# A change to a kernel

A Trainium2 kernel in raw Bass. Each change is traced through the code before it is run; then its result is given, and at the end why.

## The inputs

From the reference program:

~~~python
D_MODEL = 1024
BATCH = 1
SEQ = 1024
DEPTH = 1
DEC_BATCH = 8
DEC_SEQ = 1
PAST_LEN = 1024
PAGE_SIZE = 128
DIL_GROUPS = ((128, 1), (512, 4), (2048, 16))
N_GROUPS = len(DIL_GROUPS)
HEADS_PER_GROUP = 4
ATT_HEADS = N_GROUPS * HEADS_PER_GROUP
ATT_HEAD_DIM = 64
ATT_WIDTH = ATT_HEADS * ATT_HEAD_DIM
ATT_OUT_WIDTH = HEADS_PER_GROUP * ATT_HEAD_DIM
ALIBI_EXP = 8.0
DN_HEADS = 4
DN_HEAD_DIM = 128
DN_WIDTH = DN_HEADS * DN_HEAD_DIM
DN_CONV = 4
DN_CHUNK = 64
DT_MIN = 1e-3
DT_MAX = 1e-1
D_FF = 2816
FFN_CONV = 3
DEEPNORM_ALPHA = (2 * DEPTH) ** 0.25
DEEPNORM_BETA = (8 * DEPTH) ** -0.25
LN_EPS = 1e-5
RMS_EPS = 1e-6
OFF_DN_QKV = 3 * ATT_WIDTH
OFF_DN_Z = OFF_DN_QKV + 3 * DN_WIDTH
OFF_DN_BETA = OFF_DN_Z + DN_WIDTH
OFF_DN_A = OFF_DN_BETA + DN_HEADS
OFF_GATE = OFF_DN_A + DN_HEADS
IN_WIDTH = OFF_GATE + 2 * D_MODEL
kernel_name = 'hybrid_dilated_attn_gated_deltanet_convffn_deepnorm_step'
~~~

The reference program's inputs, by name, type and shape:

~~~text
x_prompt: float32 [1, 1024, 1024]
x_sample: float32 [8, 1, 1024]
cache_kv_w128: float32 [1, 8, 128, 2, 4, 64]
cache_kv_w512: float32 [1, 8, 512, 2, 4, 64]
cache_kv_w2048: float32 [1, 8, 1024, 2, 4, 64]
state_dn_conv: float32 [1, 8, 3, 1536]
state_dn_S: float32 [1, 8, 4, 128, 128]
state_ffn_conv: float32 [1, 8, 2, 2816]
w_in: float32 [1, 1024, 6408]
w_dn_conv: float32 [1, 4, 1536]
dn_a_log: float32 [1, 4]
dn_dt_bias: float32 [1, 4]
dn_onorm_w: float32 [1, 128]
w_att_out: float32 [1, 256, 1024]
w_dn_out: float32 [1, 512, 1024]
w_o: float32 [1, 1024, 1024]
ln1_g: float32 [1, 1024]
ln1_b: float32 [1, 1024]
w_up: float32 [1, 1024, 5632]
w_ffn_conv: float32 [1, 3, 2816]
b_ffn_conv: float32 [1, 2816]
w_down: float32 [1, 2816, 1024]
ln2_g: float32 [1, 1024]
ln2_b: float32 [1, 1024]
~~~

## The kernel

This version passes the check below. Parts that the changes do not touch are left out, as marked.

~~~python
import numpy as np
import concourse.bass as bass
from concourse import mybir
from collections import namedtuple
from contextlib import ExitStack
F32 = mybir.dt.float32
F32R = mybir.dt.float32r
ALU = mybir.AluOpType
ACT = mybir.ActivationFunctionType
AX = mybir.AxisListType
P = 128
D_MODEL, SEQ, SAMPLES = 1024, 1024, 8
# ... lines 13 to 18 left out
THIRDS = 3
TW = TOK // THIRDS
KT = D_MODEL // P
FT = D_FF // P
# ... lines 23 to 51 left out
U_MIX = U_BRANCH + KT
U_FFN = U_MIX + KT
# ... lines 54 to 56 left out
LAST_USED = 3 * (U_FFN - U_BRANCH + len(PIECES) * KT)
PLAIN = 2
QUADS = FT - PLAIN
U_DOWN = U_FFN + 2 * PLAIN
U_LAST = U_DOWN + (len(PIECES) - 1) * KT
U_QUAD = U_LAST + KT
UNITS = U_QUAD + 2 * QUADS
TH, TQ = TOK // 2, TOK // 4
KH = KT // 2
PRODUCTS = 7
EVICTS = 7
# ... lines 68 to 73 left out
def third(j):
    return slice(j * TW, (j + 1) * TW)
def build(nc, I, O):
    ctx = ExitStack()
    with ctx:
        def sem(name):
            return ctx.enter_context(nc.semaphore(name))
# ... lines 81 to 94 left out
        wh = held(ctx, "wh", [P, 2, KT * P], F32R)
        wl = held(ctx, "wl", [P, 2, KT * P], F32R)
# ... lines 97 to 181 left out
        with late:
# ... lines 183 to 186 left out
            with ExitStack() as zone:
                wsum = held(zone, "wsum", [P, 4, KH * P])
                qh, ql = (held(zone, n, [P, PRODUCTS - 4, KH * P], F32R) for n in ("qh", "ql"))
                p1, u2 = (held(zone, n, [P, 2, TQ]) for n in ("p1", "u2"))
# ... lines 191 to 206 left out
        U = ctx.enter_context(nc.psum_tensor("U", [P, 3, 512], F32))
        B34 = ctx.enter_context(nc.psum_tensor("B34", [P, 2, 512], F32))
        B56 = ctx.enter_context(nc.psum_tensor("B56", [P, 2, 512], F32))
# ... lines 210 to 216 left out
        w_hi, w_lo = sem("w_hi"), sem("w_lo")
        slice_done = sem("slice_done")
# ... lines 219 to 253 left out
        front_done = sem("front_done")
# ... lines 255 to 271 left out
        p_done = Later(front_done, TILES)
        q_high, p1_taken, s_high = (Later(s, TILES) for s in (kd_ready, vp_ready, qs_taken))
        hid_high, hid_low_dve = (Later(s, TILES + 1) for s in (of_high, of_ready))
        q_low, first_low, hid_low_pool = Later(k_rooted, TILES), Later(o_rooted, TILES), Later(rs_ready, 2)
        s_sum, s_low_dve, w_sum, evicted, q_step = (
# ... lines 277 to 280 left out
        def since(eng, s, n):
            eng.wait_ge(s.sem, n + s.spent)
# ... lines 283 to 341 left out
        LO, HI = slice(0, HB), slice(HB, P)
        QUARTER = [slice(n * QB, (n + 1) * QB) for n in range(4)]
        def quarter_blocks(which=range(4)):
            for h in range(DN_H):
                for n in which:
                    yield h, n, QUARTER[n], slice(h * QB, (h + 1) * QB)
# ... lines 348 to 379 left out
        def mix_weights(f):
            if f < 2:
                return by_k(wh[:, f, :]), by_k(wl[:, f, :])
# ... lines 383 to 388 left out
                for f in range(KT):
                    yield j, f, j * KT + f
        LAST_PAIRS = {13: ((0, 0),), 14: ((0, 1),), 16: ((0, 2), (0, 3)), 19: ((1, 0),), 20: ((1, 1),), 21: ((1, 2),)}
        LAST_AFFINE = {14: ((0, 0),), 15: ((0, 1),), 17: ((0, 2), (0, 3)), 20: ((1, 0),), 21: ((1, 1),), 22: ((1, 2),)}
        LN_CENTRED = (PAIRS, THIRDS * PAIRS + PAIRS)
        LAST_SUMS = {5: (0, 1), 6: (2, 3), 7: (4, 5), 8: (6, 7), 15: (14, 15), 16: (), 22: (21, 22), 23: (23,)}
        SUMMED = {}
        for s in range(5, 3 * KT):
            for n in LAST_SUMS.get(s, (s - 1,)):
                SUMMED[n] = s
        def two(q):
            return slice(2 * q, 2 * q + 2)
        LN_BANKS = ((B34[:, 0, :], B34[:, 1, :]), (B56[:, 0, :], B56[:, 1, :]), (B34[:, 0, :], B34[:, 1, :]))
        OPEN_A, OPEN_B = (U[:, 0, 0:TW], U[:, 2, 0:TW], U[:, 0, 0:TW]), (U[:, 1, 0:TW], B7[:, 0:TW], U[:, 2, 0:TW])
        def pieces():
            f0, u0, before = 0, U_DOWN, 3 * (U_FFN - U_BRANCH)
            for n, x in zip(PIECES, ((xh, xl), (hh, hl), (xh, xl))):
                yield n, f0, u0, before, x
                f0, u0, before = f0 + n, u0 + KT, before + 3 * KT
        def windows(eng, loop):
            yield 0
            with eng.Fori(0, loop) as i:
                yield i + 1
        FINAL = QUADS - 1
        BANK_X, BANK_Y, BANK_Z = B34[:, :, 0:TQ], B56[:, :, 0:TQ], U[:, 0:2, 0:TQ]
        flat = lambda t: t.rearrange("p k t -> p (k t)")
        fp = lambda t: t.bitcast(F32)
        halves = (slice(0, TH), slice(TH, TOK))
        ks_of = (slice(0, KH), slice(KH, KT))
        def block_of(t, r, c):
# ... lines 419 to 435 stand in the diff
            if isinstance(w, int) and w == 0:
# ... lines 437 to 443 stand in the diff
            sp.dma_start(stage[:, 0, :], I["wu"][0]).then_inc(w_in[0], 16)
            for i, (a, b) in enumerate(X_PIECES):
                sp.dma_start(xraw[:, a:b, :], I["xT"][:, a:b, :]).then_inc(x_in[i], 16)
            sp.dma_start(stage[:, 1, :], I["wu"][1]).then_inc(w_in[1], 16)
            def load(u, par):
                sp.wait_ge(w_lo, u - 1)
                sp.dma_start(stage[:, par, :], I["wu"][bass.ds(u, 1)].squeeze(0)).then_inc(w_in[par], 16)
            sp.dma_start(O["dnrows"], I["dnrows"][:, 1:3, :]).then_inc(shifted, 16)
            sp.dma_start(O["ffnrows"], I["ffnrows"][:, 1:2, :]).then_inc(shifted, 16)
            for u, par, _ in bulk(sp):
                load(u + 2, par)
            def next_bias(g):
                sp.wait_ge(biased, g * BLOCKS)
                sp.dma_start(bias[:], I["bias"][g]).then_inc(bias_in, 16)
                if g == 2:
                    sp.wait_ge(taken, ALL_QKV)
                    for grp in range(GROUPS):
                        keep = min(DIL[grp][0], SEQ)
                        sp.dma_start(O[f"kv{grp}"], qkv[:, GT[grp] + 2:GT[grp] + 6, SEQ - keep:TOK]).then_inc(
                            kv_stored, 16)
            def rows_out(f, n):
                sp.wait_ge(conv_out, f + 2)
                sp.dma_start(dn_scr[bass.ds(f, 1), :, 0:n].squeeze(0), thb[:, 0:n]).then_inc(conv_stored, 16)
            def turned_out(f, par):
                sp.wait_ge(rows_turned, f + 1)
                for q in range(4):
                    dst = tok_scr[bass.ds(f, 1)].squeeze(0).rearrange("(n t) (q e) -> q t n e", t=QB, e=QB)[q]
                    sp.dma_start(dst, pre[QUARTER[q], par, 3:3 + SEQ].rearrange("t (n e) -> t n e", e=QB)).then_inc(
                        turned_stored[par], 16)
            def cached(n, dst, sems):
# ... lines 474 to 477 left out
            for b, par, g, n, prev, kind in blocks_of(sp, next_bias):
# ... lines 479 to 498 left out
                elif g == 1:
# ... lines 500 to 601 left out
                sp.wait_ge(used, f * 3 + 3)
                gates_of(f + 2, par)
                x_of(f, 1)
            for f in range(KT - 2, KT):
                load(f + (U_BRANCH + 2), f % 2)
            x_of(KT - 2, 2)
            sp.wait_ge(state_stored, 16 * (1 + DN_H))
            sp.dma_start(fstate[:], I["fstate"]).then_inc(fstate_in, 16)
            for u, par, _ in pairs(sp, U_MIX + 2, U_FFN - U_MIX):
                load(u, par)
            half = PAST[2] // 2
            parts = ((2, 0, half), (2, half, PAST[2] - 1), (1, 0, PAST[1] - 1), (0, 0, PAST[0] - 1))
            def shift_out(n):
                g, a, b = parts[n % len(parts)]
                x = n // len(parts)
                sp.dma_start(O[f"shift{g}"][x:x + 1, a:b], I[f"cache{g}"][x:x + 1, 1 + a:1 + b, :]).then_inc(shifted, 16)
            def quad_load(w):
                for c in range(2):
                    sp.dma_start(stage[:, c, :], I["wu"][U_QUAD + 2 * w + c]).then_inc(quad_in.sem, 16)
            def hidden_out(F):
                sp.wait_ge(f_prod, (F + 2) * THIRDS)
                sp.dma_start(hid_scr[F], cc[:]).then_inc(hid_out.sem, 16)
            def hidden_in(n, f0, dst):
                sp.dma_start(dst, hid_scr[f0:f0 + dst.shape[1]].rearrange("f p t -> p f t")).then_inc(hid_in[n].sem, 16)
            def res_in(n, a, b):
                sp.dma_start(acc[:, a:b, :], res_scr[:, a:b, :]).then_inc(res_back[n].sem, 16)
            load(U_FFN + 2, 0)
            load(U_FFN + 3, 1)
            sp.wait_ge(ln_aff, THIRDS * PAIRS)
            sp.dma_start(res_scr, acc[:]).then_inc(res_saved.sem, 16)
            hidden_out(0)
# ... lines 633 to 656 stand in the diff
            hidden_in(4, PIECES[0], hf[:])
            load(U_DOWN + 3, 1)
            hidden_out(FT - 1)
            res_in(2, 4, KT)
            for u, par, _ in pairs(sp, U_DOWN + 4, KT - 2):
                load(u, par)
            sp.wait_ge(slice_done, 3 * (U_DOWN + KT))
            since(sp, hid_out, 16 * FT)
            hidden_in(5, FT - PIECES[-1], xf[:, 0:PIECES[-1], :])
            for u, par, _ in pairs(sp, U_DOWN + KT + 2, U_LAST - U_DOWN - KT - 2):
                load(u, par)
            for u in range(U_LAST, U_LAST + 3):
                sp.wait_ge(w_lo, u - 1)
                sp.dma_start(stage[:, u % 2, 0:PIECES[-1] * P], I["wu"][u][:, 0:PIECES[-1] * P]).then_inc(w_in[u % 2], 16)
            sp.wait_ge(slice_done, 3 * U_LAST)
            for n, a, b in ((0, 0, 2), (1, 2, 4), (2, 4, 5)):
                sp.dma_start(dws[:, a:b, :], I["wu"][U_LAST + 3 + a:U_LAST + 3 + b, :, 0:PIECES[-1] * P].rearrange(
                    "u p c -> p u c")).then_inc(last_in[n], 16)
            sp.dma_start(O["ffnconv"], ftails[:]).then_inc(ftail_stored, 16)
            for j in range(THIRDS):
                for q in range(PAIRS):
                    sp.wait_ge(ln_aff, (THIRDS + j) * PAIRS + q + 1)
                    sp.dma_start(O["y"][:, two(q), third(j)], acc[:, two(q), third(j)]).then_inc(y_stored, 16)
            sp.wait_ge(y_stored, 16 * THIRDS * PAIRS)
            sp.wait_ge(ftail_stored, 16)
            sp.wait_ge(shifted, 16 * (2 + 4 * SAMPLES))
        @block.gpsimd
        def _(pool):
            def low(u, par):
                pool.wait_ge(w_hi, u + 1)
                nc.gpsimd.tensor_tensor(wl[:, par, :], stage[:, par, :], wh[:, par, :].bitcast(F32),
                                        ALU.subtract).then_inc(w_lo, 1)
# ... lines 689 to 699 left out
            for u, par, _ in pairs(pool, 0, U_GATE):
                low(u, par)
            pool.wait_ge(half_set, 1)
            low(U_GATE, 0)
            low(U_GATE + 1, 1)
            low(U_GATE + 2, 0)
            low(U_GATE + 3, 1)
            low(U_GATE + EARLY, 0)
            for i, u, units in tiles():
                if i < TILES:
                    norm_root(i)
                for x in range(units):
                    low(u + (x + 1), (u + x + 1) % 2)
                if i > 0:
                    out_root(i - 1)
            for u in range(U_BRANCH - BESIDE_SAMPLES, U_BRANCH):
                low(u + 1, (u + 1) % 2)
# ... lines 717 to 727 left out
            for u, par, _ in pairs(pool, U_BRANCH + 1, U_MIX - U_BRANCH):
                low(u, 1 - par)
            low(U_MIX + 1, 1)
            for f in range(2, KT):
                a, b = mix_weights(f)
                pool.wait_ge(w_hi, U_MIX + f + 1)
                nc.gpsimd.tensor_tensor(b, by_k(stage[:, f % 2, :]), a.bitcast(F32), ALU.subtract).then_inc(w_lo, 1)
            root(0, 0)
            root(0, 1)
            low(U_FFN, 0)
            low(U_FFN + 1, 1)
            for q in range(PAIRS):
                h_lows(0, q)
            h_lows(1, 0)
            h_lows(1, 1)
            root(0, 2)
            for j, q in ((1, 2), (1, 3), (2, 0), (2, 1), (2, 2), (2, 3)):
                h_lows(j, q)
            low(U_FFN + 2, 0)
            low(U_FFN + 3, 1)
            def quad_low(w, p):
                since(pool, q_high, w * PRODUCTS + (p + 1))
                h, l = place(p)
                nc.gpsimd.tensor_tensor(l, SOURCE[p][0], fp(h), ALU.subtract).then_inc(q_low.sem, 1)
            def hidden_low(n, xs, k):
                since(pool, hid_high, n + 1)
                h, l, full = (t[:, k, :] for t in xs)
                nc.gpsimd.tensor_tensor(l, full, fp(h), ALU.subtract).then_inc(hid_low_pool.sem, 1)
            for w in windows(pool, FINAL - 1):
                for p in range(PRODUCTS):
                    quad_low(w + 1, p)
# ... lines 759 to 767 stand in the diff
                low(U_DOWN + KT + 2 + f, f % 2)
            for u in range(U_LAST + 1, U_QUAD):
                n = u - U_LAST - 1
                pool.wait_ge(w_hi, u + 1)
                src = stage[:, u % 2, 0:PIECES[-1] * P] if n < 2 else dws[:, n - 2, :]
                nc.gpsimd.tensor_tensor(dwl[:, n, :], src, dwh[:, n, :].bitcast(F32), ALU.subtract).then_inc(w_lo, 1)
            for j in range(THIRDS):
                root(1, j)
        @block.tensor
        def _(pe):
            def products(dst, par, j, ks, x=None, first=True, last=True):
                hi, lo = x or (xh, xl)
                for n, (k, xk) in enumerate(ks):
                    w = slice(k * P, (k + 1) * P)
                    for m, (a, b) in enumerate(((wh, hi), (wl, hi), (wh, lo))):
                        ins = nc.tensor.matmul(dst, a[:, par, w], b[:, xk, third(j)],
                                               start=first and n == 0 and m == 0,
                                               stop=last and n == len(ks) - 1 and m == 2)
                return ins
            def slice_start(u, par, j, n=KT):
                after(pe, taken, u * 3 + (j - 2))
                pe.wait_ge(w_lo, u + 1)
                return products(U[:, j, 0:TW], par, j, [(k, k) for k in range(n)], last=n == KT)
            def slice_rest(par, j, n):
                products(U[:, j, 0:TW], par, j, [(k, k) for k in range(n, KT)], first=False).then_inc(slice_done, 1)
            def unit_slice(u, par, j):
                slice_start(u, par, j).then_inc(slice_done, 1)
            ba_bank = (B34[0:16, 0, 0:TW], B34[0:16, 1, 0:TW], B56[0:16, 0, 0:TW])
            for k in range(KT):
                w = slice(k * P, (k + 1) * P)
                first, last = k == 0, k == KT - 1
                pe.wait_ge(x_hi, k + 1)
                for j in range(THIRDS):
                    nc.tensor.matmul(U[:, j, 0:TW], wh[:, 0, w], xh[:, k, third(j)], start=first, stop=False)
# ... lines 802 to 806 left out
                for j in range(THIRDS):
                    nc.tensor.matmul(U[:, j, 0:TW], wl[:, 0, w], xh[:, k, third(j)], start=False, stop=False)
# ... lines 809 to 813 left out
                for j in range(THIRDS):
                    ins = nc.tensor.matmul(U[:, j, 0:TW], wh[:, 0, w], xl[:, k, third(j)], start=False, stop=last)
                    if last:
                        ins.then_inc(slice_done, 1)
# ... lines 818 to 831 left out
            for b, par, g, n, prev, kind in blocks_of(pe):
# ... lines 833 to 837 left out
                for h in range(HPG):
                    hp, j = h % 2, h // 2
                    rows = slice(64 * hp, 64 * hp + 64)
# ... lines 841 to 872 left out
            def quarter(u, par, j, c):
                if c == 0:
                    pe.wait_ge(taken, u * 3 + (j - 2))
                for m in range(4 * c, 4 * c + 4):
                    a, x = ((wh, xh), (wl, xh), (wh, xl))[m % 3]
# ... lines 878 to 880 left out
                if c == 5:
                    ins.then_inc(slice_done, 1)
# ... lines 883 to 942 left out
            heads = [(h, slice(h * P, (h + 1) * P)) for h in range(DN_H)]
# ... lines 944 to 976 left out
            for i, u, units in tiles():
# ... lines 978 to 1002 left out
                for lv in range(LEVELS):
# ... lines 1004 to 1012 left out
                    elif lv == LEVELS - 2:
# ... lines 1014 to 1043 left out
                    elif lv == LEVELS - 2:
# ... lines 1045 to 1106 left out
            def branch(f, par, skip_wait):
                u = f + U_BRANCH
                pe.wait_ge(w_lo, u + 1)
                for j in range(THIRDS):
# ... lines 1111 to 1113 left out
                    products(dbank[j][:, 0:TW], par, j, [(k, k) for k in range(2, 6)], (oh, ol)).then_inc(slice_done, 1)
# ... lines 1115 to 1138 left out
            def from_used(u, par, j, n, parts, ks):
                pe.wait_ge(used, n)
                pe.wait_ge(w_lo, u + 1)
                products(U[:, j, 0:TW], par, j, ks, parts).then_inc(slice_done, 1)
# ... lines 1143 to 1150 left out
            for f, j, s in mix_slices():
                pe.wait_ge(used, MIX_USED + s - 2)
                pe.wait_ge(w_lo, U_MIX + f + 1)
                if s < 2:
                    mix_products(f, j, s, range(KT - 1), last=False)
                    if s == 1:
                        for t in (0, 1):
                            pe.wait_ge(m_low, 3 * KT - 2 + t)
                            mix_products(0, t, t, (KT - 1,), first=False).then_inc(slice_done, 1)
# ... lines 1160 to 1169 left out
                ins.then_inc(slice_done, 1)
            def ffn_slice(dst, par, j, ks, first=True, last=True):
                ins = products(dst, par, j, all_k[ks], (hh, hl), first, last)
                if last:
                    ins.then_inc(slice_done, 1)
            def first_tile():
                pe.wait_ge(w_lo, U_FFN + 1)
                for j in range(THIRDS):
# ... lines 1178 to 1181 left out
                    for q in range(PAIRS):
                        pe.wait_ge(h_low, j * PAIRS + q + 1)
                        ffn_slice(OPEN_A[j], 0, j, slice(2 * q, 2 * q + 2), q == 0, q == PAIRS - 1)
                        if j == 0 and q == 1:
                            ln_stats(0, 2)
                    if j == 0:
                        pe.wait_ge(w_lo, U_FFN + 2)
                        pe.wait_ge(used, MIX_USED + 3 * KT - 1)
                    if j == 2:
                        pe.wait_ge(a_taken, 2)
                    ffn_slice(OPEN_B[j], 1, j, slice(0, 5), last=False)
                    if j == 0:
                        ln_spread(0, 2)
                    ffn_slice(OPEN_B[j], 1, j, slice(5, KT), first=False)
            def plain_tile(u):
                pe.wait_ge(a_taken, THIRDS)
                pe.wait_ge(w_lo, u + 1)
                for j in range(THIRDS):
                    if j:
                        pe.wait_ge(f_prod, THIRDS + 2 * j - 1)
                    products(U[:, j, 0:TW], 0, j, all_k, (hh, hl)).then_inc(slice_done, 1)
                for j in range(THIRDS):
                    pe.wait_ge(a_taken, THIRDS + j + 1)
                    pe.wait_ge(w_lo, u + 2)
                    products(U[:, j, 0:TW], 1, j, all_k, (hh, hl)).then_inc(slice_done, 1)
            first_tile()
            plain_tile(U_FFN + 2)
            def quad_product(w, p):
                weight_low(pe, w, p)
                (wa, wb), (xa, xb), bank = place(p), LEFT[p], INTO[p]
                for q in range(2):
                    for k in range(KH):
                        c, t = slice(k * P, (k + 1) * P), slice(q * TQ, (q + 1) * TQ)
                        for m, (a, x) in enumerate(((wa, xa), (wb, xa), (wa, xb))):
                            ins = nc.tensor.matmul(bank[:, q, :], a[:, c], x[:, k, t],
                                                   start=k == 0 and m == 0, stop=k == KH - 1 and m == 2)
# ... lines 1218 to 1256 stand in the diff
                            if n == KT - 1:
                                ins.then_inc(slice_done, 1)
                else:
                    since(pe, hid_low_pool, KT)
                    for j in range(THIRDS):
                        from_used(u0, 0, j, before + j - 2, x, all_k)
                for j in range(THIRDS):
                    from_used(u0 + 1, 1, j, 3 + before + j - 2, x, all_k)
                for f, par, i in pairs(pe, 2, KT - 2):
                    for j in range(THIRDS):
                        from_used(f + u0, par, j, f * 3 + (before + j - 2), x, all_k)
            since(pe, hid_low_pool, KT + PIECES[-1])
            for j, f, s in last_slices():
                after(pe, used, before + s - 2)
                pe.wait_ge(w_lo, U_LAST + f + 1)
                ks = range(PIECES[-1])
                whf, wlf = (wh[:, 0], wl[:, 0]) if f == 0 else (dwh[:, f - 1], dwl[:, f - 1])
                for k in ks:
                    c = slice(k * P, (k + 1) * P)
                    if k == 2 and s in (10, 13, 17, 19):
                        {10: ln_stats, 13: ln_spread, 17: ln_stats, 19: ln_spread}[s](1, s // 16)
                    for m, (a, b) in enumerate(((whf, xh), (wlf, xh), (whf, xl))):
                        ins = nc.tensor.matmul(U[:, s % 3, 0:TW], a[:, c], b[:, k, third(j)], start=k == 0 and m == 0,
                                               stop=k == ks[-1] and m == 2)
                ins.then_inc(slice_done, 1)
            ln_stats(1, 2)
            ln_spread(1, 2)
        @block.scalar
        def _(act):
            act.dma_start(wba[:], I["wba"]).then_inc(wba_in, 16)
            act.dma_start(cst[:], I["cst"]).then_inc(consts_in, 16)
            act.dma_start(sconv[:], I["sconv"]).then_inc(consts_in, 16)
            act.dma_start(bac[:], I["bac"].to_broadcast([P, 2, DN_H])).then_inc(consts_in, 16)
            def high(u, par):
                act.wait_ge(w_in[par], (u - par) * 8 + 16)
                after(act, slice_done, u * 3 - 3)
                nc.scalar.activation(wh[:, par, :], stage[:, par, :], ACT.Copy).then_inc(w_hi, 1)
            def take(u, j, dst):
                act.wait_ge(slice_done, u * 3 + (j + 1))
# ... lines 1296 to 1318 left out
            for b, par, g, n, prev, kind in blocks_of(act):
# ... lines 1320 to 1359 left out
                elif kind == "z":
# ... lines 1361 to 1368 left out
            def quarter(u, par, j, c):
                if c == 5:
                    act.wait_ge(slice_done, u * 3 + (j + 1))
# ... lines 1372 to 1544 left out
            def affine(ln, j, q):
# ... lines 1546 to 1551 left out
                if ln == 0:
                    act.wait_ge(ln_aff, j * PAIRS + q + 1)
                    act.wait_ge(slice_done, MIX_SLICE + 2 * KT + 4 + 2 * j)
# ... lines 1555 to 1558 left out
            def ffn_high(n):
                act.wait_ge(w_in[n], U_FFN * 8 + 16)
                act.wait_ge(slice_done, MIX_SLICE + 2 * KT + n + 1)
                nc.scalar.activation(wh[:, n, :], stage[:, n, :], ACT.Copy).then_inc(w_hi, 1)
            high(U_MIX + 1, 1)
            act.wait_ge(slice_done, MIX_SLICE)
            act.wait_ge(used, MIX_USED)
            for f, j, s in mix_slices():
                if s in (0, 2, 4, 6, 8, 10):
                    mix_high(2 + s // 2)
                if s in (17, 18):
                    ffn_high(s - 17)
                square(f, j, s, MIX_USED + s + 1)
                for pair in MIX_AFFINE.get(s, ()):
                    affine(0, *pair)
            affine(0, 1, 3)
            def open_copy(j):
                act.wait_ge(slice_done, U_FFN * 3 + 2 * j + 1)
                nc.scalar.activation(ab[:, 2 + j * TW:2 + (j + 1) * TW], OPEN_A[j], ACT.Copy).then_inc(a_taken, 1)
            open_copy(0)
            for q in range(PAIRS - 1):
                affine(0, 2, q)
            open_copy(1)
            affine(0, 2, PAIRS - 1)
            open_copy(2)
            def gelu(F):
                nc.scalar.activation(gl[:], cc[:], ACT.Gelu_apprx_tanh, bias=cst[:, bass.ds(F + C_FFB, 1)]).then_inc(f_gelu, 1)
            def plain_copy(j):
                act.wait_ge(slice_done, (U_FFN + 2) * 3 + (j + 1))
                nc.scalar.activation(ab[:, 2 + j * TW:2 + (j + 1) * TW], U[:, j, 0:TW], ACT.Copy).then_inc(a_taken, 1)
            def s_highs(n, i):
                since(act, s_sum, n)
                nc.scalar.activation(s_of(xh, i), s_of(xf, i), ACT.Copy).then_inc(s_high.sem, 1)
            def quad_high(w, p):
                if p == 0:
                    since(act, quad_in, w * 32 + 32)
# ... lines 1595 to 1603 stand in the diff
                    since(act, p_done, w * PRODUCTS + (p + 1 - PRODUCTS))
                nc.scalar.activation(place(p)[0], SOURCE[p][0], ACT.Copy).then_inc(q_high.sem, 1)
            def hidden_high(xs, k):
# ... lines 1607 to 1613 stand in the diff
            act.wait_ge(f_step, FFN_STEPS)
            gelu(0)
            plain_copy(0)
            plain_copy(1)
            s_highs(1, 0)
            plain_copy(2)
            s_highs(2, 1)
            quad_high(0, 0)
# ... lines 1622 to 1633 stand in the diff
                    since(act, q_step, w * QUAD_STEPS)
                    gelu(w + (PLAIN - 1))
                for p in range(PRODUCTS):
                    quad_high(w + 1, p)
            for w in windows(act, FINAL - 1):
                quad_window(w)
            p1_copy(FINAL)
            since(act, q_step, FINAL * QUAD_STEPS)
            gelu(FT - 2)
            for x in range(2):
                act.wait_ge(w_in[x], (U_DOWN * 8) + 16)
                since(act, p_done, FINAL * PRODUCTS + 2 + 2 * x)
                nc.scalar.activation(wh[:, x, :], stage[:, x, :], ACT.Copy).then_inc(w_hi, 1)
            for n in range(4):
                since(act, hid_in[n], 16)
                for k in range(*HID_ROWS[n]):
                    hidden_high((xh, xl, xf), k)
            for f in range(KT):
                high(U_DOWN + 2 + f, f % 2)
                if f == 0:
                    since(act, q_step, QUADS * QUAD_STEPS)
                    gelu(FT - 1)
                    since(act, hid_in[4], 16)
                for k in range(2 * f, min(2 * f + 2, KT)):
                    hidden_high((hh, hl, hf), k)
            since(act, hid_in[5], 16)
            for f in range(KT - 1):
                high(U_DOWN + KT + 2 + f, f % 2)
                if f < PIECES[-1]:
                    hidden_high((xh, xl, xf), f)
            act.wait_ge(slice_done, 3 * U_LAST)
            for u in range(U_LAST + 1, U_QUAD):
                n = u - U_LAST - 1
                if n < 2:
                    act.wait_ge(w_in[u % 2], (u - u % 2) * 8 + 16)
                elif n % 2 == 0:
                    act.wait_ge(last_in[n // 2 - 1], 16)
                src = stage[:, u % 2, 0:PIECES[-1] * P] if n < 2 else dws[:, n - 2, :]
                nc.scalar.activation(dwh[:, n, :], src, ACT.Copy).then_inc(w_hi, 1)
            act.wait_ge(f_prod, (FT + 1) * THIRDS)
            for j, f, s in last_slices():
                n = s if f < 4 else max(s, SUMMED[s - 3] + 1)
                square(f, j, s, LAST_USED - 3 * KT + n + 1)
                for pair in LAST_AFFINE.get(s, ()):
                    affine(1, *pair)
            affine(1, 1, PAIRS - 1)
# ... lines 1680 to 1682 left out
        def _(dve):
# ... lines 1684 to 1871 left out
            def coefs(t):
                th = slice(t * DN_H, (t + 1) * DN_H)
# ... lines 1874 to 1941 left out
            for i, _, _ in tiles():
# ... lines 1943 to 1957 left out
                for lv in range(LEVELS):
# ... lines 1959 to 1973 left out
                    elif lv == LEVELS - 2:
# ... lines 1975 to 2072 left out
            for f, par, i in pairs(dve, 0, KT):
                dve.wait_ge(gates_in[par], (f - par) * 8 + 16)
                after(dve, m_low, f * 3)
                for j in range(THIRDS):
                    dve.wait_ge(slice_done, (f + U_BRANCH) * 3 + (j + 1))
# ... lines 2078 to 2084 left out
                for j in range(THIRDS):
                    dve.wait_ge(m_high, f * 3 + (j + 1))
                    x = (slice(None), bass.ds(f, 1), third(j))
# ... lines 2088 to 2124 left out
            for f, j, s in mix_slices():
                dve.wait_ge(slice_done, MIX_SLICE + s + 1)
# ... lines 2127 to 2163 left out
            def plain_gate(F):
                dve.wait_ge(f_gelu, F + 1)
                for j in range(THIRDS):
                    dve.wait_ge(slice_done, (U_FFN + 2 * F) * 3 + (2 * j + 2 if F == 0 else 3 + j + 1))
                    g = OPEN_B[j] if F == 0 else U[:, j, 0:TW]
                    nc.vector.tensor_tensor(cc[:, third(j)], gl[:, third(j)], g, ALU.mult).then_inc(f_prod, 1)
            def s_sums():
                dve.wait_ge(ln_aff, THIRDS * PAIRS)
                dve.wait_ge(slice_done, 3 * U_FFN)
# ... lines 2173 to 2180 left out
            def s_lows(n, i):
                since(dve, s_high, n)
                since(dve, s_sum, 4)
                nc.vector.tensor_tensor(s_of(xl, i), s_of(xf, i), fp(s_of(xh, i)), ALU.subtract).then_inc(s_low_dve.sem, 1)
            def weight_sums(w):
                since(dve, quad_in, w * 32 + 32)
                if isinstance(w, int) and w == 1:
                    since(dve, first_low, PRODUCTS)
                elif not isinstance(w, int):
                    since(dve, q_low, w * PRODUCTS - PRODUCTS)
                nc.vector.tensor_tensor(T1, B12, B11, ALU.subtract).then_inc(w_sum.sem, 1)
                since(dve, w_sum, w * 4 + 1)
                nc.vector.tensor_tensor(T2, B22, T1, ALU.subtract).then_inc(w_sum.sem, 1)
                nc.vector.tensor_tensor(T3, B22, B12, ALU.subtract).then_inc(w_sum.sem, 1)
                since(dve, w_sum, w * 4 + 2)
                nc.vector.tensor_tensor(T4, B21, T2, ALU.subtract).then_inc(w_sum.sem, 1)
            def first_weight_low(p):
                since(dve, q_high, OPENING.index(p) + 1)
                h, l = place(p)
                nc.vector.tensor_tensor(l, SOURCE[p][0], fp(h), ALU.subtract).then_inc(first_low.sem, 1)
            def quad_conv(w):
                F = w + PLAIN
                qs.item(w, QUAD_STEPS)
                w3 = taps(F)
                since(dve, evicted, w * EVICTS + EVICTS)
                since(dve, hid_out, F * 16)
                conv_part(qs, w3, 0, SEQ)
                conv_samples(qs, F, w3)
            gq_flat = gq[:].rearrange("p a q t -> p (a q t)")
            def ab_half(r):
                return ab[:, 2 + r * TH:2 + (r + 1) * TH].rearrange("p (q t) -> p q t", q=2)
# ... lines 2212 to 2240 stand in the diff
            since(dve, res_saved, 16)
            dve.wait_ge(h_low, THIRDS * PAIRS)
            since(dve, s_sum, 4)
            weight_sums(0)
            since(dve, w_sum, 4)
            first_weight_low(0)
# ... lines 2247 to 2288 stand in the diff
                    dve.wait_ge(slice_done, (f + u0) * 3 + (j + 1))
                    a = acc[:, bass.ds(f, 1), third(j)].squeeze(1)
                    nc.vector.scalar_tensor_tensor(a, a, scale, U[:, j, 0:TW], ALU.mult, ALU.add).then_inc(used, 1)
            for n, f0, u0, before, _ in pieces():
                if f0 + n == FT:
                    break
                if f0 == 0:
                    since(dve, res_back[0], 16)
                    down_sums(u0, 0, ALPHA)
                    quad_conv(FINAL)
                    quad_gate(FINAL)
                    since(dve, res_back[1], 16)
                    down_sums(u0, 1, ALPHA)
                    down_sums(u0, 2, ALPHA)
                    down_sums(u0, 3, ALPHA)
                    since(dve, res_back[2], 16)
                    for f, par, i in pairs(dve, 4, KT - 4):
                        down_sums(u0, f, ALPHA)
                else:
                    for f, par, i in pairs(dve, 0, KT):
                        down_sums(u0, f, 1.0)
                dve.wait_ge(used, before + 3 * KT)
            since(dve, hid_out, 16 * FT)
            for j, f, s in last_slices():
                dve.wait_ge(slice_done, 3 * U_LAST + s + 1)
                a = acc[:, f, third(j)]
                if s in (10, 17):
                    ln_moments(1, s // 16)
                nc.vector.tensor_tensor(a, a, U[:, s % 3, 0:TW], ALU.add).then_inc(used, 1)
                for n in LAST_SUMS.get(s, (s - 1,) if s > 5 else ()):
# ... lines 2319 to 2455 left out
~~~

## The check

Each version is built for the chip and then run in the instruction-level simulator with its race detector on. The run must end, and the outputs must be finite and agree with the reference within bounds. A version can fail by a data race, a semaphore race, a deadlock, NaN or inf, wrong values, a read of memory that it has not written, or a refusal by the build. The simulator fills memory that was never written with NaN and refuses most reads of bytes that still belong to an earlier tile.

## Change 1, to the kernel above

~~~diff
--- before.py
+++ after.py
@@ -419,17 +419,19 @@
             return t[:, ks_of[c], halves[r]]
         def s_of(t, i):
             return flat(t[:])[:, i * KH * TH:(i + 1) * KH * TH].rearrange("p (k t) -> p k t", k=KH)
+        SLOT = (0, 1, 4, 2, 3, 5, 6)
         def place(p):
-            if p < 4:
-                c = slice(p % 2 * KH * P, (p % 2 + 1) * KH * P)
-                return wh[:, p // 2, c], wl[:, p // 2, c]
-            return qh[:, p - 4, :], ql[:, p - 4, :]
+            n = SLOT[p]
+            if n < 4:
+                c = slice(n % 2 * KH * P, (n % 2 + 1) * KH * P)
+                return wh[:, n // 2, c], wl[:, n // 2, c]
+            return qh[:, n - 4, :], ql[:, n - 4, :]
         B11, B12, B21, B22 = (stage[:, c, r * KH * P:(r + 1) * KH * P] for r in range(2) for c in range(2))
         T1, T2, T3, T4 = (wsum[:, n, :] for n in range(4))
-        SOURCE = ((B11, 0), (T2, 2), (T1, 1), (T3, 3), (B21, 0), (B22, 0), (T4, 4))
+        SOURCE = ((B11, 0), (T2, 2), (B21, 0), (T1, 1), (T3, 3), (T4, 4), (B22, 0))
         LEFT = tuple((block_of(hh, r, c), block_of(hl, r, c)) if i is None else (s_of(xh, i), s_of(xl, i))
-                     for i, r, c in ((None, 0, 0), (1, 0, 0), (0, 0, 0), (2, 0, 0), (None, 0, 1), (3, 0, 0), (None, 1, 1)))
-        OPENING = (0, 1, 4, 5, 6, 2, 3)
+                     for i, r, c in ((None, 0, 0), (1, 0, 0), (None, 0, 1), (0, 0, 0), (2, 0, 0), (None, 1, 1), (3, 0, 0)))
+        OPENING = (0, 1, 2, 3, 4, 6, 5)
         HID_ROWS = ((2, 4), (0, 2), (4, 6), (6, 8))
         HID_ORDER = tuple(k for a, b in HID_ROWS for k in range(a, b))
         def weight_low(eng, w, p):
@@ -437,7 +439,7 @@
                 since(eng, first_low, OPENING.index(p) + 1)
             else:
                 since(eng, q_low, w * PRODUCTS + (p + 1 - PRODUCTS))
-        INTO = (BANK_X, BANK_Y, BANK_Z, BANK_Y, BANK_X, BANK_Z, BANK_Y)
+        INTO = (BANK_X, BANK_Y, BANK_X, BANK_Z, BANK_Y, BANK_X, BANK_Z)
         block = ctx.enter_context(nc.Block())
         @block.sync
         def _(sp):
@@ -633,24 +635,23 @@
             sp.wait_ge(w_lo, U_DOWN)
             quad_load(0)
             for w in range(FINAL):
-                weight_low(sp, w, 5)
+                weight_low(sp, w, 6)
                 since(sp, w_sum, w * 4 + 4)
                 quad_load(w + 1)
                 hidden_out(PLAIN + w - 1)
                 for n in (2 * w, 2 * w + 1):
                     if n < len(parts) * SAMPLES:
                         shift_out(n)
-            weight_low(sp, FINAL, 5)
+            weight_low(sp, FINAL, 6)
             since(sp, w_sum, FINAL * 4 + 4)
             for u in (U_DOWN, U_DOWN + 1):
                 sp.dma_start(stage[:, u % 2, :], I["wu"][u]).then_inc(w_in[u % 2], 16)
             hidden_out(FT - 2)
             since(sp, hid_out, 16 * PIECES[0])
-            for n, done in ((0, 2), (1, 3), (2, 4), (3, 6)):
+            res_in(0, 0, 1)
+            for n, done in ((0, 2), (1, 4), (2, 5), (3, 7)):
                 since(sp, p_done, FINAL * PRODUCTS + done)
                 hidden_in(n, HID_ROWS[n][0], xf[:, slice(*HID_ROWS[n]), :])
-            since(sp, p_done, QUADS * PRODUCTS)
-            res_in(0, 0, 1)
             res_in(1, 1, 4)
             load(U_DOWN + 2, 0)
             since(sp, hid_out, 16 * (PIECES[0] + PIECES[1]))
@@ -759,9 +760,9 @@
             low(U_DOWN, 0)
             low(U_DOWN + 1, 1)
             for f in range(KT):
+                low(U_DOWN + 2 + f, f % 2)
                 for k in range(2 * f, min(2 * f + 2, KT)):
                     hidden_low(KT + k, (hh, hl, hf), k)
-                low(U_DOWN + 2 + f, f % 2)
             for f in range(KT - 1):
                 if f < PIECES[-1]:
                     hidden_low(2 * KT + f, (xh, xl, xf), f)
@@ -1218,39 +1219,39 @@
                 ins.then_inc(p_done.sem, 1)
             for w in windows(pe, FINAL):
                 opens = isinstance(w, int)
-                since(pe, evicted, w * EVICTS - 2)
+                since(pe, evicted, w * EVICTS - 1)
                 quad_product(w, 0)
                 if opens:
                     since(pe, s_low_dve, 1)
-                since(pe, evicted, w * EVICTS)
                 quad_product(w, 1)
+                since(pe, p1_taken, w + 1)
+                quad_product(w, 2)
                 if opens:
                     since(pe, s_low_dve, 2)
                     pe.wait_ge(f_prod, (PLAIN + 1) * THIRDS)
-                since(pe, evicted, w * EVICTS - 1)
-                quad_product(w, 2)
+                since(pe, evicted, w * EVICTS)
+                quad_product(w, 3)
                 if opens:
                     since(pe, s_low_dve, 3)
                 since(pe, evicted, w * EVICTS + 1)
-                quad_product(w, 3)
-                since(pe, p1_taken, w + 1)
                 quad_product(w, 4)
+                since(pe, evicted, w * EVICTS + 2)
+                quad_product(w, 5)
                 if opens:
                     since(pe, s_low_dve, 4)
-                since(pe, evicted, w * EVICTS + 4)
-                quad_product(w, 5)
-                since(pe, evicted, w * EVICTS + 3)
+                since(pe, evicted, w * EVICTS + 5)
                 quad_product(w, 6)
             for n, f0, u0, before, x in pieces():
                 if f0 + n == FT:
                     break
                 if f0 == 0:
                     pe.wait_ge(w_lo, u0 + 1)
-                    since(pe, evicted, QUADS * EVICTS - 1)
                     for n, k in enumerate(HID_ORDER):
                         since(pe, hid_low_dve, n + 1)
                         c = slice(k * P, (k + 1) * P)
-                        for j in range(THIRDS):
+                        for j in range(THIRDS) if n else (2, 0, 1):
+                            if n == 0 and j == 0:
+                                since(pe, evicted, QUADS * EVICTS)
                             for m, (a, b) in enumerate(((wh, xh), (wl, xh), (wh, xl))):
                                 ins = nc.tensor.matmul(U[:, j, 0:TW], a[:, 0, c], b[:, k, third(j)], start=n == 0 and m == 0,
                                                        stop=n == KT - 1 and m == 2)
@@ -1595,9 +1596,9 @@
                 if SOURCE[p][1]:
                     since(act, w_sum, w * 4 + SOURCE[p][1])
                 if isinstance(w, int) and w == 0:
-                    if p < 4:
-                        act.wait_ge(slice_done, (U_FFN + 3 + p // 2) * 3)
-                    elif p == 4:
+                    if SLOT[p] < 4:
+                        act.wait_ge(slice_done, (U_FFN + 3 + SLOT[p] // 2) * 3)
+                    else:
                         since(act, res_saved, 16)
                         act.wait_ge(h_low, THIRDS * PAIRS)
                 else:
@@ -1607,7 +1608,7 @@
                 nc.scalar.activation(xs[0][:, k, :], xs[2][:, k, :], ACT.Copy).then_inc(hid_high.sem, 1)
             def p1_copy(w):
                 since(act, p_done, w * PRODUCTS + 1)
-                since(act, evicted, w * EVICTS - 2)
+                since(act, evicted, w * EVICTS - 5)
                 nc.scalar.activation(p1[:], BANK_X, ACT.Copy).then_inc(p1_taken.sem, 1)
             high(U_FFN + 2, 0)
             high(U_FFN + 3, 1)
@@ -1622,12 +1623,13 @@
             quad_high(0, 1)
             s_highs(4, 2)
             s_highs(4, 3)
-            for p in OPENING[2:5]:
-                quad_high(0, p)
+            quad_high(0, OPENING[2])
+            quad_high(0, OPENING[3])
+            quad_high(0, OPENING[4])
             act.wait_ge(f_step, 2 * FFN_STEPS)
             gelu(1)
-            quad_high(0, 2)
-            quad_high(0, 3)
+            quad_high(0, OPENING[5])
+            quad_high(0, OPENING[6])
             def quad_window(w):
                 p1_copy(w)
                 if not (isinstance(w, int) and w == 0):
@@ -2212,29 +2214,30 @@
             def quad_gate(w):
                 dve.wait_ge(f_gelu, w + (PLAIN + 1))
                 nc.vector.tensor_tensor(cc[:], gl[:], gq_flat, ALU.mult).then_inc(f_prod, THIRDS)
-            def sum_early(w):
+            def from_y(w):
                 since(dve, p_done, w * PRODUCTS + 2)
                 since(dve, p1_taken, w + 1)
                 nc.vector.tensor_tensor(u2[:], p1[:], BANK_Y, ALU.add).then_inc(evicted.sem, 1)
-            def sum_third(w):
+            def first_values(w):
                 since(dve, p_done, w * PRODUCTS + 3)
+                nc.vector.tensor_tensor(ab_half(0), p1[:], BANK_X, ALU.add).then_inc(evicted.sem, 1)
+            def first_gates(w):
+                since(dve, p_done, w * PRODUCTS + 4)
                 since(dve, evicted, w * EVICTS + 1)
                 dve.wait_ge(f_prod, (w + PLAIN + 1) * THIRDS)
                 nc.vector.tensor_tensor(gq[:, 0], u2[:], BANK_Z, ALU.add).then_inc(evicted.sem, 1)
-            def sum_fourth(w):
-                since(dve, p_done, w * PRODUCTS + 4)
-                since(dve, evicted, w * EVICTS + 2)
+            def second_gates(w):
+                since(dve, p_done, w * PRODUCTS + 5)
+                since(dve, evicted, w * EVICTS + 3)
                 nc.vector.tensor_tensor(u2[:], u2[:], BANK_Y, ALU.add).then_inc(evicted.sem, 1)
-                since(dve, evicted, w * EVICTS + 3)
+                since(dve, evicted, w * EVICTS + 4)
                 nc.vector.tensor_tensor(gq[:, 1], u2[:], BANK_Z, ALU.add).then_inc(evicted.sem, 1)
-            def sum_late(w):
-                since(dve, p_done, w * PRODUCTS + 5)
-                nc.vector.tensor_tensor(ab_half(0), p1[:], BANK_X, ALU.add).then_inc(evicted.sem, 1)
+            def second_values(w):
                 since(dve, p_done, w * PRODUCTS + 6)
+                nc.vector.tensor_tensor(ab_half(1), u2[:], BANK_X, ALU.add).then_inc(evicted.sem, 1)
+            def end_gates(w):
+                since(dve, p_done, w * PRODUCTS + 7)
                 nc.vector.tensor_tensor(gq[:, 0], gq[:, 0], BANK_Z, ALU.add).then_inc(evicted.sem, 1)
-            def sum_end(w):
-                since(dve, p_done, w * PRODUCTS + 7)
-                nc.vector.tensor_tensor(ab_half(1), u2[:], BANK_Y, ALU.add).then_inc(evicted.sem, 1)
             plain_conv(0)
             plain_gate(0)
             s_sums()
@@ -2247,42 +2250,46 @@
             s_lows(2, 1)
             first_weight_low(1)
             plain_conv(1)
+            first_weight_low(2)
             s_lows(1, 0)
-            for p in OPENING[2:5]:
-                first_weight_low(p)
             plain_gate(1)
-            first_weight_low(2)
-            s_lows(3, 2)
             first_weight_low(3)
             for w in windows(dve, FINAL - 1):
                 if isinstance(w, int):
-                    sum_early(w)
+                    from_y(w)
+                    s_lows(3, 2)
+                    for p in OPENING[4:]:
+                        first_weight_low(p)
+                    first_values(w)
+                    first_gates(w)
                     s_lows(4, 3)
-                    sum_third(w)
-                    sum_fourth(w)
+                    second_gates(w)
+                    second_values(w)
                     weight_sums(w + 1)
                 else:
                     quad_conv(w - 1)
-                    sum_early(w)
+                    from_y(w)
                     quad_gate(w - 1)
-                    sum_third(w)
+                    first_values(w)
+                    first_gates(w)
                     weight_sums(w + 1)
-                    sum_fourth(w)
-                sum_late(w)
-                sum_end(w)
+                    second_gates(w)
+                    second_values(w)
+                end_gates(w)
             def hidden_low(n, k):
                 since(dve, hid_high, n + 1)
                 nc.vector.tensor_tensor(xl[:, k, :], xf[:, k, :], fp(xh[:, k, :]), ALU.subtract).then_inc(hid_low_dve.sem, 1)
             quad_conv(FINAL - 1)
-            sum_early(FINAL)
+            from_y(FINAL)
             quad_gate(FINAL - 1)
-            sum_third(FINAL)
-            sum_fourth(FINAL)
+            first_values(FINAL)
+            first_gates(FINAL)
             for n, k in enumerate(HID_ORDER):
                 if n == 2:
-                    sum_late(FINAL)
+                    second_gates(FINAL)
+                    second_values(FINAL)
                 if n == 6:
-                    sum_end(FINAL)
+                    end_gates(FINAL)
                 hidden_low(n, k)
             def down_sums(u0, f, scale):
                 for j in range(THIRDS):
~~~

### Trace

1. The hunks in order:
   - Setup: `SLOT` remaps product to weight slot in `place` (`wh`/`wl`, `qh`/`ql`); `SOURCE`, `LEFT`, `OPENING` and `INTO` are reordered.
   - SP: `weight_low(sp, w, 6)`; `hidden_in` thresholds become 2, 4, 5, 7; `res_in(0, 0, 1)` moves earlier.
   - Pool: `low(U_DOWN + 2 + f, ...)` goes before the `hidden_low` pair.
   - PE: new waits on `evicted`, `p1_taken` and `s_low_dve`; the first down slice runs j in the order 2, 0, 1.
   - ACT: opening slot test by `SLOT`; the `p1_copy` wait becomes `w * EVICTS - 5`; opening order.
   - DVE: the sum functions are renamed and reordered over X, Y, Z, `u2`, `gq`, `ab`; the opening and the final window follow.

2. Algebra. p0 = B11 with (0,0), p1 = T2 with S1, p2 = B21 with (0,1), p3 = T1 with S0, p4 = T3 with S2, p5 = T4 with (1,1), p6 = B22 with S3. Each pair is the old pair under a new number. `ab` half 0 is p0+p2; half 1 is u2(p0+p1+p4)+p5; `gq[:,0]` is u2+p3+p6; `gq[:,1]` is u2+p4+p3. These are the old sums.

3. PSUM banks in window w, where `evicted` runs +1 `from_y`, +2 `first_values`, +3 `first_gates`, +4 and +5 `second_gates`, +6 `second_values`, +7 `end_gates`.
   - p0 into X: the last X reader was +6 of w-1, which is 7w-1; the wait is `w * EVICTS - 1`.
   - p1 into Y: the last reader was 7w-3, covered.
   - p2 into X: `since(pe, p1_taken, w + 1)` follows the copy of X.
   - p3 into Z: the last reader was 7w, waited.
   - p4 into Y waits +1, p5 into X waits +2, p6 into Z waits +5.
   
   Every overwrite has its reader behind it.

4. `p1` and `u2`. `p1_copy` overwrites `p1`, last read by `first_values` of w-1 at 7w-5, which is the new constant. `second_gates` waits +3 before changing `u2` and +4 before reading it. `second_values` comes after that +4 wait. `end_gates` reads `gq[:,0]`, written at +3. Closed.

5. Does `first_values` overwrite `ab` while `quad_conv(w - 1)` still reads it? `quad_gate(w - 1)` stands between and waits on `f_gelu`, which ACT raises after `since(act, q_step, w * QUAD_STEPS)`. For w = 0, `plain_gate(1)` waits on `gelu(1)`, after `f_step`. The conv is complete either way.

6. Opening counts. ACT issues highs 0, 1, 2, 3, 4, 6, 5, and DVE issues lows in the same order, so `OPENING.index(p) + 1` matches for both. The S lows run S1, S0, S2, S3; PE asks 1 before p1, 2 before p3, 3 before p4, 4 before p6. SP's `weight_low(sp, 0, 6)` waits for six lows, which include the stage readers p0, p2, p6. For w >= 1, p = 6 gives `q_low` 7w, all lows of that window. Slots 4 to 6 wait for `res_saved` on ACT, and DVE waits for it before `weight_sums(0)`.

7. Is there a cycle? In window 0 DVE's `from_y` needs p1 and `p1_copy(0)`; both depend only on earlier DVE work. Lows 4, 6, 5 and S2 come before the waits on p3 to p6. Later, `weight_sums(w + 1)` needs the load after all lows of w, which need products of w-1 only. In the last window DVE does hidden lows 0 and 1 (p_done +2), then `second_gates`, then lows 2 to 5 (+4, +5), then `end_gates`. PE's wait for `QUADS * EVICTS` is met from there. No cycle.

8. The hidden rows overwrite S regions: rows 2–3 hold S1 (p1, done 2), 0–1 hold S0 (p3, done 4), 4–5 hold S2 (p4, done 5), 6–7 hold S3 (p6, done 7). SP's tuple gives exactly 2, 4, 5, 7.

9. `res_in(0, 0, 1)` now precedes the wait for all products. If `acc` shares bytes with `zone`, where `wsum` is the first tensor, row 0 falls on T sums, whose readers SP has awaited through `weight_low(sp, FINAL, 6)` and `w_sum`. The layout lines are left out, so this is not settled here.

10. First down slice. U[:, 2] is not in `BANK_Z`, and its last reader `plain_gate(1)` is behind the `f_prod` wait. j = 0 waits for +7 of the last window, and j = 1 follows it in PE order. The pool swap matches ACT's order, `high` then `hidden_high`.

11. The slots have other users: who else overwrites `wh` after the products? ACT, after the last window, in printed lines that the diff leaves alone:
   `since(act, p_done, FINAL * PRODUCTS + 2 + 2 * x)`
   `nc.scalar.activation(wh[:, x, :], stage[:, x, :], ACT.Copy)`
   For x = 0 the wait is +2, so p0 and p1 are done. They hold slots 0 and 1, which make up `wh[:, 0]`; this is right.
   For x = 1 the wait is +4, so p0 to p3 are done. `wh[:, 1]` is slots 2 and 3. Under the old `place` these were p2 and p3, both done at +4. Under `SLOT = (0, 1, 4, 2, 3, 5, 6)`, slot 3 belongs to p4, whose completion is +5.

12. Does another wait hold ACT until p4 is done? Before this line ACT has `p1_copy(FINAL)` (p_done +1), `gelu(FT - 2)` after `q_step` of conv FINAL-1, and `w_in[1]`. That last is the load of `U_DOWN + 1`, which SP issues after the FINAL lows and `w_sum` only. None names p4. On PE, p4 waits on `evicted` +1, `weight_low` and nothing from this ACT copy. So PE reads `wh[:, 1, 512:1024]` as stationary weights for p4 while ACT, released by p3, writes all of `wh[:, 1, :]`. The Trainium skill's architecture page says engines run in parallel and only semaphores order them.

13. The race spreads: the copy raises `w_hi`, and Pool's `low(U_DOWN + 1, 1)` then writes `wl[:, 1, :]`, which p4 also reads, again with no wait on +5. If weights change in mid-product the values are wrong as well, but the unordered access comes first.

14. Weighing. The banks, the opening counts, the hidden rows and the waits for the sums hold. The final overwrite of `wh[:, 1]` kept a threshold of +4 that belonged to the old slot map, and the accesses are unordered on every schedule. The forecast is a data race between ACT's copy and the last window's product 4, with wrong values as its possible consequence.

Verdict before the run: it fails with a data race (chance of passing: 4 in 100).

### Result

The version failed with a data race.

~~~text
RaceCondition: Single-core race (core 0)
WRITE(wh) without proper synchronization with prior op READ(wh) which is PE instruction #10400, but this WRITE is only synchronized with PE instructions through #10385.
Prior Instruction I-8094 :  PE Matmult out=[dt.float32@B56_set+512:[[1024, 128], [1, 258]]] in=[dt.float32r@xl_set+4386:[[8256, 128], [1, 258]], dt.float32r@wh_set+1536:[[2048, 128], [1, 128]]] start_tensor_calc=False stop_tensor_calc=False tile_size=(128, 128) tile_position=(0, 0) 
Current Instruction I-11179 : ACT Activation wait:S[front_done]>=145 out=[dt.float32r@wh_set+1024:[[2048, 128], [1, 1024]]] in=[dt.float32@stage_set+1024:[[2048, 128], [1, 1024]], 0, 1, 0] func=ActivationFunctionType.Copy  update:S[w_hi]++1
~~~

## Trying a fix

Steps 11 and 12 found this: ACT's copy into `wh_set+1024`, 1024 elements, covers `wh_set+1536`, slot 3, which PE #10400 reads for product 4 into `B56_set`. The `front_done>=145` wait, +4, reaches only #10385. For x = 1 it must be +5.

~~~diff
--- before.py
+++ after.py
@@ -1645,5 +1645,5 @@
             for x in range(2):
                 act.wait_ge(w_in[x], (U_DOWN * 8) + 16)
-                since(act, p_done, FINAL * PRODUCTS + 2 + 2 * x)
+                since(act, p_done, FINAL * PRODUCTS + 2 + 3 * x)
                 nc.scalar.activation(wh[:, x, :], stage[:, x, :], ACT.Copy).then_inc(w_hi, 1)
             for n in range(4):
~~~

The wait stays +2 for x = 0 and becomes +5 for x = 1, so both halves of `wh[:, 1]` are free, and Pool's low copy inherits the order through `w_hi`. Product 4 needs only `from_y(FINAL)` and lows already made, nothing from this copy, so no cycle arises. The main remaining risk is the earlier `res_in(0, 0, 1)`, whose byte layout is left out, or another fault hidden behind the first. Chance of passing: 88 in 100.

The patched version passed the check.

The run confirms that +5 for `x = 1` orders ACT's copy after product 4, and the check found no second fault; the patched version was not run on a chip. It is a cure. The copy of `wh[:, 1, :]`, and the ACT work behind it, can no longer overlap product 4; the change's reordering stays whole. The pass also covers the early `res_in(0, 0, 1)` in the simulator.

## Why change 1 failed

A copy that refills a weight buffer has to wait for the last product that reads any slot of it. The rule comes from the Trainium skill's architecture page, which calls unsynchronized concurrent access to the same memory a real hazard. Before the change, slots 2 and 3 held products 2 and 3, so +4 protected them. On a chip, product 4 could multiply by changed weights; this was not run.

The trace in hindsight. The forecast was right. Steps 11 and 12 decided it, and they hold: the renumbering moved a slot's last reader past a threshold in a line that the diff leaves alone.

Step 9 rested on left-out layout lines for `acc`. The patched version keeps the moved `res_in(0, 0, 1)` and passed, which settles that doubt for the checker only. The further write of `wl[:, 1, :]` by Pool in step 13 was not reported. In the patched version it waits for the `w_hi` increment of the later copy, so it is ordered too.

To carry over. When a change renumbers which product uses which buffer slot, check every count threshold that later reuses those slots, including lines the diff leaves untouched: each reuse must be ordered, by that count or by another wait, after every product that reads the bytes it overwrites.
